# A change to a kernel

A Trainium2 kernel in raw Bass. Each change is traced through the code before it is run; then its result is given, and at the end why.

## The inputs

From the reference program:

~~~python
D_MODEL = 1024
BATCH = 1
SEQ = 1024
DEPTH = 1
RET_HEADS = 4
RET_DK = 128
RET_DV = 256
GLA_HEADS = 4
GLA_DK = 128
GLA_DV = 256
GLA_GATE_RANK = 16
GLA_GATE_NORMALIZER = 16.0
CHUNK = 128
N_BRANCHES = 2
N_EXPERTS = 16
EC_CAPACITY_FACTOR = 2
D_FF = 2816
ROPE_THETA = 10000.0
NORM_EPS = 1e-6
RET_QK = RET_HEADS * RET_DK
RET_V = RET_HEADS * RET_DV
GLA_QK = GLA_HEADS * GLA_DK
GLA_V = GLA_HEADS * GLA_DV
IN_SPLITS = (RET_QK, RET_QK, RET_V, RET_V,
             GLA_QK, GLA_QK, GLA_V, GLA_V, 2 * GLA_GATE_RANK,
             N_BRANCHES * D_MODEL)
D_IN = sum(IN_SPLITS)
kernel_name = 'hybrid_retention_gla_ec_moe_encoder'
_drawn_inputs = setup_inputs
def setup_inputs(seed: int = 0) -> dict:
    key = jax.random.key(seed)
    ks = jax.random.split(key, 24)
    L, D = DEPTH, D_MODEL
    f32 = jnp.float32
    def dense(k, shape, fan_in):
        return jax.random.normal(k, shape, f32) * fan_in ** -0.5
    def gain(k, shape):
        return 1.0 + 0.02 * jax.random.normal(k, shape, f32)
    gamma0 = 1.0 - 2.0 ** (-5.0 - np.arange(RET_HEADS))
    logit0 = jnp.asarray(np.log(gamma0) - np.log1p(-gamma0), f32)
    return {
        'x': jax.random.normal(ks[0], (BATCH, SEQ, D), f32),
        'positions': jnp.broadcast_to(jnp.arange(SEQ, dtype=jnp.int32), (BATCH, SEQ)),
        'norm_mix': gain(ks[1], (L, D)),
        'w_in': dense(ks[2], (L, D, D_IN), D),
        'ret_decay_fwd': logit0 + 0.05 * jax.random.normal(ks[3], (L, RET_HEADS), f32),
        'ret_decay_bwd': logit0 + 0.05 * jax.random.normal(ks[4], (L, RET_HEADS), f32),
        'ret_norm': gain(ks[5], (L, RET_V)),
        'gla_gate_w_fwd': dense(ks[6], (L, GLA_GATE_RANK, GLA_QK), GLA_GATE_RANK),
        'gla_gate_b_fwd': 0.1 * jax.random.normal(ks[7], (L, GLA_QK), f32),
        'gla_gate_w_bwd': dense(ks[8], (L, GLA_GATE_RANK, GLA_QK), GLA_GATE_RANK),
        'gla_gate_b_bwd': 0.1 * jax.random.normal(ks[9], (L, GLA_QK), f32),
        'gla_norm': gain(ks[10], (L, GLA_V)),
        'w_branch_ret': dense(ks[11], (L, RET_V, D), RET_V),
        'w_branch_gla': dense(ks[12], (L, GLA_V, D), GLA_V),
        'w_out': dense(ks[13], (L, D, D), D),
        'norm_ffn': gain(ks[14], (L, D)),
        'w_router': dense(ks[15], (L, D, N_EXPERTS), D),
        'w_gate': dense(ks[16], (L, N_EXPERTS, D, D_FF), D),
        'w_up': dense(ks[17], (L, N_EXPERTS, D, D_FF), D),
        'w_down': dense(ks[18], (L, N_EXPERTS, D_FF, D), D_FF),
        'norm_final': gain(ks[19], (D,)),
    }
def setup_inputs(seed=0):
    import zlib
    import numpy as np
    out = dict(_drawn_inputs(seed))
    spreads = {}
    factors = {'ret_norm': 5.868,
     'gla_gate_b_fwd': 4.179,
     'gla_gate_b_bwd': 4.279,
     'gla_norm': 6.069,
     'norm_ffn': 3.961,
     'norm_final': 2.833}
    for name, (base, spread) in spreads.items():
        noise = np.random.default_rng([zlib.crc32(name.encode()), seed]).standard_normal(out[name].shape)
        drawn = base * np.exp(spread * noise) if base else spread * noise
        out[name] = jnp.asarray(drawn.astype(out[name].dtype))
    for name, factor in factors.items():
        out[name] = (out[name] * factor).astype(out[name].dtype)
    return out
~~~

## The kernel

This version passes the check below. Parts that the changes do not touch are left out, as marked.

~~~python
from contextlib import ExitStack
import numpy as np
import concourse.bass as bass
from concourse import mybir
ALU = mybir.AluOpType
ACT = mybir.ActivationFunctionType
F32 = mybir.dt.float32
F32R = mybir.dt.float32r
I32 = mybir.dt.int32
U32 = mybir.dt.uint32
AX_X = mybir.AxisListType.X
P = 128
SEQ = 1024
D = 1024
NT = SEQ // P
KC = D // P
# ... lines 17 to 23 left out
EPS = 1e-6
QK_SCALE = DK ** -0.5
GATE_NORMALIZER = 16.0
COLS = 256
# ... lines 28 to 38 left out
    half = DK // 2
# ... lines 40 to 56 left out
        self.eng, self.sem, self.base, self.n = eng, sem, 0, 0
# ... lines 58 to 64 left out
    def link(self, ins):
        self.mark(ins)
        self.wait()
def inverse_root(nc, chain, out, root, square, scratch):
    chain.link(nc.vector.reciprocal(out, root))
    chain.link(nc.vector.tensor_tensor(scratch, out, out, ALU.mult))
    chain.link(nc.vector.tensor_tensor(scratch, scratch, square, ALU.mult))
    chain.link(nc.vector.tensor_scalar(scratch, scratch, -0.5, 1.5, ALU.mult, ALU.add))
    chain.link(nc.vector.tensor_tensor(out, out, scratch, ALU.mult))
def product(nc, out, x, w, x_at, w_at, chunks=KC, start=True, stop=True):
    for kc in range(chunks):
        for xi, wi in ((0, 0), (0, 1), (1, 0)):
            last = nc.tensor.matmul(out, x_at(x[xi], kc), w_at(w[wi], kc),
                                    start=start and kc == 0 and (xi, wi) == (0, 0),
                                    stop=stop and kc == chunks - 1 and (xi, wi) == (1, 0))
    return last
def normalize_input(nc, sems, x_in, x, norm_mix, consts, cst, hT):
    with ExitStack() as ctx:
        sb = lambda n, s, d=F32: ctx.enter_context(nc.sbuf_tensor(n, s, d))
        sem = lambda n: sems.enter_context(nc.semaphore(n))
# ... lines 85 to 87 left out
        stat = sb("n1_stat", [P, 5, NT])
        val = sb("n1_val", [P, 2, 4, P])
        tp = [ctx.enter_context(nc.psum_tensor(f"n1_tp{b}", [P, 4, P], F32)) for b in range(2)]
        small_in = sem("n1_small_in")
        squared = sem("n1_squared")
        rooted = sem("n1_rooted")
        meaned = sem("n1_meaned")
        dve_chain = sem("n1_dve_chain")
        normed = sem("n1_normed")
# ... lines 97 to 100 left out
        ident = cst[:, C_IDENT:C_IDENT + P]
        with nc.Block() as block:
            @block.sync
            def _(sp):
                sp.dma_start(x_sb[:, 0, :], x[0, 0:P, :]).then_inc(x_in[0], 16)
                sp.dma_start(cst[:], consts).then_inc(small_in, 16)
                sp.dma_start(gain[:], norm_mix).then_inc(small_in, 16)
                for t in range(1, NT):
                    sp.dma_start(x_sb[:, t, :], x[0, t * P:(t + 1) * P, :]).then_inc(x_in[t], 16)
            @block.scalar
            def _(act):
                def split_high(u):
                    act.wait_ge(scaled, u + 1)
                    t, c0 = u // 2, 4 * (u % 2)
                    nc.scalar.activation(hT[0][:, c0:c0 + 4, t * P:(t + 1) * P], val[:, u % 2],
                                         ACT.Copy).then_inc(high, 1)
                act.wait_ge(small_in, 32)
                for t in range(NT):
                    act.wait_ge(x_in[t], 16)
                    nc.scalar.activation(xn[:, t, :], x_sb[:, t, :], ACT.Square,
                                         accum_out=stat[:, 0, t:t + 1]).then_inc(squared, 1)
                    act.wait_ge(meaned, t + 1)
                    nc.scalar.activation(stat[:, 1, t:t + 1], stat[:, 3, t:t + 1], ACT.Sqrt).then_inc(rooted, 1)
                    for half in range(2) if t else ():
                        split_high(2 * (t - 1) + half)
                for half in range(2):
                    split_high(2 * (NT - 1) + half)
# ... lines 128 to 160 left out
            def _(pe):
                pe.wait_ge(small_in, 32)
                for u in range(2 * NT):
                    t = u // 2
                    pe.wait_ge(normed, t + 1)
                    if u >= 2:
                        pe.wait_ge(scaled, u - 1)
                    for c in range(4):
                        kc = 4 * (u % 2) + c
                        last = nc.tensor.transpose(tp[u % 2][:, c, :], xn[:, t, kc * P:(kc + 1) * P], ident)
                    last.then_inc(transposed, 1)
def heads(nc, sems, branch, w_in, decay, gain_cols, positions, gate_w, gate_b, cst, hT, out_T, gates):
# ... lines 173 to 185 left out
    with ExitStack() as ctx:
        sb = lambda n, s, d=F32: ctx.enter_context(nc.sbuf_tensor(f"{branch}_{n}", s, d))
        sem = lambda n: sems.enter_context(nc.semaphore(f"{branch}_{n}"))
        psum = lambda n, s: ctx.enter_context(nc.psum_tensor(f"{branch}_{n}", s, F32))
        w_raw = sb("w_raw", [P, KC, COLS])
        w_part = [[sb(f"w_part{i}{k}", [P, KC, COLS], F32R) for k in range(2)] for i in range(2)]
# ... lines 192 to 213 left out
        proj = [psum(f"proj{b}", [P, 512]) for b in range(2)]
        work = [psum(f"work{b}", [P, 512]) for b in range(2)]
        out = psum("out", [P, NT, DV])
        w_loaded = sem("w_loaded")
        w_high = sem("w_high")
        w_split = sem("w_split")
        proj_done = sem("proj_done")
        proj_taken = sem("proj_taken")
# ... lines 222 to 228 left out
        rooted = sem("rooted")
# ... lines 230 to 237 left out
        small_in = sem("small_in")
        ident = cst[:, C_IDENT:C_IDENT + P]
# ... lines 240 to 280 left out
        block = ctx.enter_context(nc.Block())
# ... lines 282 to 309 left out
        def _(pool):
            pool.sem_inc(stage_free, 1)
            pool.sem_inc(m_free, 2)
            with pool.Fori(0, HEADS) as h:
                def store_gates(i):
                    pool.wait_ge(proj_taken, 16 * h + proj_unit(DD, i) + 1 + 2)
                    pool.dma_start(gates.rearrange("(t p) n -> p t n", p=P)[
                        :, 2 * i:2 * i + 2, bass.ds(h * COLS + m_out, COLS)], m_stage[:, i % 2]
                        ).then_inc(m_stored, 16)
                    pool.wait_ge(m_stored, 64 * h + 16 * (i + 1))
                    pool.sem_inc(m_free, 1)
                for i in range(4):
                    store_gates(i)
                for i in range(4):
                    wait_taken(pool, h, "flip", i)
                    pool.dma_start(out_T[bass.ds(2 * h + i % 2, 1), :, (i // 2) * 512:(i // 2) * 512 + 512]
                                   .rearrange("a p n -> p (a n)"),
                                   tmp_flat[:, i * 512:(i + 1) * 512]).then_inc(stage_stored, 16)
                pool.wait_ge(stage_stored, 64 * h + 64)
                pool.sem_inc(stage_free, 1)
# ... lines 330 to 463 left out
        def _(dve):
# ... lines 465 to 472 left out
            if ret:
# ... lines 474 to 477 left out
                for h in range(HEADS):
                    chain.link(nc.vector.tensor_scalar(dists[:, h, :], cst[:, C_AHEAD:C_AHEAD + P],
                                                       lt[:, 3, 0, h:h + 1], None, ALU.mult))
                    ins = nc.vector.scalar_tensor_tensor(out=dists[:, h, :], in0=cst[:, C_BEHIND:C_BEHIND + P],
# ... lines 482 to 505 left out
            with dve.Fori(0, HEADS) as h:
# ... lines 507 to 510 left out
                if ret:
# ... lines 512 to 523 left out
                    for k in range(2):
                        ins = nc.vector.tensor_tensor(
# ... lines 526 to 529 left out
                else:
# ... lines 531 to 560 left out
                    for k in range(2):
                        dve.wait_ge(exp_done, 4 * h + 2 + k + 1)
                        nc.vector.tensor_tensor(tmp[:, k, :], tmp[:, k, :], qk_raw[:, 1, :], ALU.mult)
                        ins = nc.vector.tensor_tensor(qw[:, k, :], qw[:, k, :], qk_raw[:, 0, :], ALU.mult)
# ... lines 565 to 568 left out
                for i in range(NT - 1):
                    wait_work(dve, h, "state", i)
                    src = bank("state", i)
# ... lines 572 to 592 left out
                else:
                    for i in range(4):
                        wait_work(dve, h, "score", i)
                        nc.vector.memset(small[:, 3, i:i + 1], 0.0)
                        src = bank("score", i)[:].rearrange("p (n w i) -> p n w i", n=2, w=2)
# ... lines 598 to 623 left out
                dve.wait_ge(rooted, h + 1)
# ... lines 625 to 633 left out
                for half in range(2):
                    dve.wait_ge(out_normed, 2 * h + half + 1)
                    at = slice(4 * half, 4 * half + 4)
# ... lines 637 to 640 left out
        def _(pe):
            ps = lambda h_, u: pe.wait_ge(proj_taken, 16 * h_ + u + 1)
            if not ret:
                pe.wait_ge(small_in, 96)
                for u in range(4):
                    k, half = u // 2, u % 2
# ... lines 647 to 656 left out
            with pe.Fori(0, HEADS) as h:
                def project(tile, i):
                    if i == 0:
                        pe.wait_ge(w_split, 4 * h + tile + 1)
                    pe.wait_ge(proj_taken, 16 * h + proj_unit(tile, i) + 1)
                    w = w_part[tile % 2]
                    if tile == A:
                        c0 = DK * (i // 2)
# ... lines 665 to 670 left out
                    last.then_inc(proj_done, 1)
# ... lines 672 to 677 left out
                if not ret:
                    pe.wait_ge(gate_ready, h + 1)
                    for i in range(4):
                        dst = begin("gate", i)
# ... lines 682 to 690 left out
                if ret:
                    for i in range(4):
                        dst = begin("turn", i)
                        pe.wait_ge(proj_taken, 16 * h + i + 1 + 2)
# ... lines 695 to 697 left out
                else:
                    pe.wait_ge(decay_logs, h + 1)
                    for i in range(4):
                        dst = begin("cum", i)
                        k = i // 2
                        tri = cst[:, (C_UPTO, C_FROM)[k]:(C_UPTO, C_FROM)[k] + P]
                        for n in range(4):
                            c = 4 * (i % 2) + n
                            at = 512 * (2 * (c // 4) + k) + DK * (c % 4)
# ... lines 707 to 711 left out
                if ret:
                    for i in range(2):
                        dst = begin("keys", i)
# ... lines 715 to 721 left out
                else:
# ... lines 723 to 725 left out
                    for i in range(4):
                        dst = begin("keys", i)
                        for n in range(2):
                            for k in range(2):
                                c = 2 * i + n
                                last = nc.tensor.transpose(dst[:, (2 * n + k) * DK:(2 * n + k + 1) * DK],
                                                           tmp[:, k, c * P:(c + 1) * P], ident)
                        last.then_inc(work_done, 1)
                for i in range(NT - 1):
                    dst = begin("state", i)
                    if i == 0:
                        pe.wait_ge(proj_taken, 16 * h + proj_unit(B, 3) + 1 + 2)
                        for j in range(2 if ret else 4):
                            wait_taken(pe, h, "keys", j)
                    for k, c in ((0, i), (1, NT - 1 - i)):
                        last = nc.tensor.matmul(dst[:, k * DV:(k + 1) * DV], kw[:, c, k, :], v_sb[:, c, :],
                                                start=True, stop=True)
                    last.then_inc(work_done, 1)
                if ret:
                    for i in range(2):
                        dst = begin("score", i)
                        for n in range(4):
                            c = slice((4 * i + n) * P, (4 * i + n + 1) * P)
                            last = nc.tensor.matmul(dst[:, n * P:(n + 1) * P], kd[:, 0, c], qd[:, 0, c],
# ... lines 750 to 752 left out
                else:
                    for i in range(4):
                        dst = begin("score", i)
                        for n in range(2):
                            for k in range(2):
                                c = slice((2 * i + n) * P, (2 * i + n + 1) * P)
                                last = nc.tensor.matmul(dst[:, (2 * n + k) * P:(2 * n + k + 1) * P], kd[:, k, c],
                                                        qd[:, k, c], start=True, stop=True)
                        last.then_inc(work_done, 1)
                wait_taken(pe, h, "state", NT - 2)
                for n in range(NT):
                    per_unit = 4 if ret else 2
                    if n % per_unit == 0:
                        wait_taken(pe, h, "score", n // per_unit)
                    c = slice(n * P, (n + 1) * P)
                    terms = [(probs[:, n, :], v_sb[:, n, :])]
                    if n > 0:
                        terms.append((qw[:, 0, c], states[:, 0, n - 1, :]))
                    if n < NT - 1:
                        terms.append((qw[:, 1, c], states[:, 1, n, :]))
                    for j, (x, y) in enumerate(terms):
                        last = nc.tensor.matmul(out[:, n, :], x, y, start=j == 0, stop=j == len(terms) - 1)
                    last.then_inc(out_done, 1)
                for i in range(2, 4):
                    project(DD, i)
                for i in range(4):
                    dst = begin("flip", i)
                    half, e = i // 2, i % 2
                    pe.wait_ge(out_gated, 2 * h + half + 1)
                    for n in range(4):
# ... lines 783 to 802 stand in the diff
        stat = sb("stat", [P, 5, NT])
        logit = sb("logit", [P, NT, EXPERTS])
        peak = sb("peak", [P, 3, NT])
        proj = [psum(f"proj{b}", [P, 512]) for b in range(2)]
        work = [psum(f"work{b}", [P, 4, P]) for b in range(2)]
        logits = psum("logits", [P, NT, EXPERTS])
        turned = [psum(f"turned{b}", [EXPERTS, 4, P]) for b in range(2)]
        w_loaded = sem("w_loaded")
        w_high = sem("w_high")
        w_split = sem("w_split")
        x_loaded = [sem(f"x_loaded{i}") for i in range(2)]
        x_high = sem("x_high")
        x_split = sem("x_split")
        side_in = [sem(f"side_in{i}") for i in range(4)]
# ... lines 817 to 823 stand in the diff
        small_in = sem("small_in")
        squared = sem("squared")
        meaned = sem("meaned")
        rooted = sem("rooted")
        normed = sem("normed")
        h_turned = sem("h_turned")
        h_copied = sem("h_copied")
        logits_done = sem("logits_done")
        x_stored = sem("x_stored")
        h_stored = sem("h_stored")
        shifted = sem("shifted")
        exped = sem("exped")
        softmaxed = sem("softmaxed")
        aff_turned = sem("aff_turned")
        aff_done = sem("aff_done")
# ... lines 839 to 988 stand in the diff
            nc.vector.tensor_tensor(logit[:], logits[:], wide(peak[:, 0, :]), ALU.subtract).then_inc(shifted, 1)
            dve.wait_ge(exped, 1)
            chain.link(nc.vector.tensor_reduce(peak[:, 1, :], logit[:], AX_X, ALU.add))
            chain.link(nc.vector.reciprocal(peak[:, 2, :], peak[:, 1, :]))
# ... lines 993 to 1040 stand in the diff
                    last = nc.tensor.transpose(turned[b][:, c, :], logit[:, 4 * b + c, :], ident)
                last.then_inc(aff_turned, 1)
def experts(nc, sems, affinity, cst, x_mid, h_mid, w_gate, w_up, w_down):
    FT = COLS
    TILES = D_FF // FT
    UNITS = 3 * TILES
    RAW, PARTS, AHEAD = 11, 3, 2
    assert UNITS % RAW == 0 and UNITS % PARTS == 0 and D_FF % FT == 0
    order = [("gate", 0), ("up", 0)]
    for i in range(1, TILES):
        order += [("gate", i), ("up", i), ("down", i - 1)]
    order.append(("down", TILES - 1))
    place = {u: k for k, u in enumerate(order)}
    ROUNDS = CAPACITY // 8
    HALVES = (slice(0, KC * FT // 2), slice(KC * FT // 2, KC * FT))
    with ExitStack() as ctx:
        sb = lambda n, s, d=F32: ctx.enter_context(nc.sbuf_tensor(f"e_{n}", s, d))
        sem = lambda n: sems.enter_context(nc.semaphore(f"e_{n}"))
        psum = lambda n, s: ctx.enter_context(nc.psum_tensor(f"e_{n}", s, F32))
        raw = [sb(f"raw{s}", [P, KC * FT]) for s in range(RAW)]
        part = [[sb(f"part{s}{k}", [P, KC * FT], F32R) for k in range(2)] for s in range(PARTS)]
        xg = sb("xg", [P, D])
        xgT = [sb(f"xgT{k}", [P, KC, P], F32R) for k in range(2)]
# ... lines 1064 to 1066 left out
        y_sb = sb("y", [P, D])
        left = [sb(f"left{k}", [EXPERTS, SEQ]) for k in range(2)]
# ... lines 1069 to 1083 left out
        w_high = sem("w_high")
        w_split = sem("w_split")
# ... lines 1086 to 1093 left out
        x_high = sem("x_high")
        x_split = sem("x_split")
# ... lines 1096 to 1104 left out
        ident = cst[:, C_IDENT:C_IDENT + P]
        block = ctx.enter_context(nc.Block())
# ... lines 1107 to 1111 left out
        def _(sp):
            def load(e, k):
                kind, i = order[k]
                if kind == "down":
                    src = w_down[0][bass.ds(e, 1), i * FT:(i + 1) * FT, :].rearrange("e (j p) n -> p (e j) n", p=P)
                    dst = raw[k % RAW][:].rearrange("p (j n) -> p j n", j=2)
                else:
                    w = w_gate if kind == "gate" else w_up
                    src = w[0][bass.ds(e, 1), :, i * FT:(i + 1) * FT].rearrange("e (c p) n -> p (e c) n", p=P)
                    dst = raw[k % RAW][:].rearrange("p (c n) -> p c n", c=KC)
                sp.dma_start(dst, src).then_inc(raw_in[k % RAW], 16)
            for k in range(RAW):
                load(0, k)
            def body(e, last):
                for k in range(UNITS - RAW if last else UNITS):
                    sp.wait_ge(w_split, UNITS * e + k + 1)
                    load(e + (k + RAW) // UNITS, (k + RAW) % UNITS)
            loop(sp, body)
        @block.gpsimd
        def _(pool):
            pool.sem_inc(y_free, 1)
            def carry_wait(at):
                nc.gpsimd.tensor_tensor(pool_idle[:, at:at + 1], cst[:, C_EPS:C_EPS + 1], cst[:, C_EPS:C_EPS + 1],
                                        ALU.add).then_inc(carried, 1)
# ... lines 1136 to 1140 left out
            def body(e, last):
# ... lines 1142 to 1150 left out
                pool.indirect_dma_start(x_mid, bass.IndirectOffsetOnAxis(ap=token_now[:, 0:1], axis=0), y_sb[:], None,
                                        compute_op=ALU.add).then_inc(scattered, 16)
                pool.wait_ge(scattered, 16 * e + 16)
                pool.sem_inc(y_free, 1)
            loop(pool, body)
        @block.scalar
        def _(act):
            act.sem_inc(y_taken, 1)
            def split_high(e, k):
# ... lines 1160 to 1162 left out
                for half in HALVES:
                    nc.scalar.activation(part[k % PARTS][0][:, half], raw[k % RAW][:, half], ACT.Copy
                                         ).then_inc(w_high, 1)
            def x_part(e, u):
                act.wait_ge(x_turned, 2 * e + u + 1)
                nc.scalar.activation(xgT[0][:, 4 * u:4 * u + 4, :], x_turn[u][:], ACT.Copy).then_inc(x_high, 1)
# ... lines 1169 to 1172 left out
            def body(e, last):
                for p in range(UNITS):
                    for i in range(TILES):
# ... lines 1176 to 1178 left out
                        if p == (place["up", i + 1] if i < TILES - 1 else place["down", i]):
                            act.wait_ge(act_turned, TILES * e + i + 1)
                            nc.scalar.activation(actT[0][:], turn[:], ACT.Copy).then_inc(act_high, 1)
# ... lines 1182 to 1198 left out
        def _(dve):
            chain = Chain(dve, dve_chain)
            dve.sem_inc(act_done, 2)
            dve.sem_inc(act_split, 1)
            def split_low(e, k):
                for n, half in enumerate(HALVES):
                    dve.wait_ge(w_high, 2 * UNITS * e + 2 * k + n + 1)
                    ins = nc.vector.tensor_tensor(part[k % PARTS][1][:, half], raw[k % RAW][:, half],
                                                  part[k % PARTS][0][:, half], ALU.subtract)
                ins.then_inc(w_split, 1)
            def x_part(e, u):
                dve.wait_ge(x_high, 2 * e + u + 1)
# ... lines 1211 to 1260 left out
        def _(pe):
# ... lines 1262 to 1266 left out
            def turn_x(e):
                pe.wait_ge(gathered, 16 * e + 16)
                for u in range(2):
                    for c in range(4):
                        kc = 4 * u + c
# ... lines 1272 to 1315 left out
        sb = lambda n, s, d=F32: ctx.enter_context(nc.sbuf_tensor(f"f_{n}", s, d))
        sem = lambda n: sems.enter_context(nc.semaphore(f"f_{n}"))
        x_sb = sb("x", [P, NT, D])
        y_sb = sb("y", [P, NT, D])
        gain_row = sb("gain_row", [P, D])
        stat = sb("stat", [P, 5, NT])
        gain_in = sem("gain_in")
        squared = sem("squared")
        meaned = sem("meaned")
        rooted = sem("rooted")
        normed = sem("normed")
# ... lines 1327 to 1330 left out
            def _(sp):
                for t in range(NT):
                    sp.dma_start(x_sb[:, t, :], x_mid[t * P:(t + 1) * P, :]).then_inc(x_in[t], 16)
                    if t == 0:
                        sp.dma_start(gain_row[:], norm_final.unsqueeze(0).to_broadcast([P, D])).then_inc(gain_in, 16)
                for t in range(NT):
                    sp.wait_ge(normed, t + 1)
                    sp.dma_start(out[0, t * P:(t + 1) * P, :], y_sb[:, t, :]).then_inc(stored, 16)
                sp.wait_ge(stored, 16 * NT)
            @block.scalar
            def _(act):
                for t in range(NT):
                    act.wait_ge(x_in[t], 32)
                    nc.scalar.activation(y_sb[:, t, :], x_sb[:, t, :], ACT.Square,
                                         accum_out=stat[:, 0, t:t + 1]).then_inc(squared, 1)
                    act.wait_ge(meaned, t + 1)
                    nc.scalar.activation(stat[:, 1, t:t + 1], stat[:, 3, t:t + 1], ACT.Sqrt).then_inc(rooted, 1)
            @block.vector
            def _(dve):
                chain = Chain(dve, dve_chain)
                dve.wait_ge(gain_in, 16)
                for t in range(NT):
                    dve.wait_ge(squared, t + 1)
                    nc.vector.tensor_scalar(stat[:, 3, t:t + 1], stat[:, 0, t:t + 1], 1.0 / D, EPS,
                                            ALU.mult, ALU.add).then_inc(meaned, 1)
                    dve.wait_ge(rooted, t + 1)
                    inverse_root(nc, chain, stat[:, 2, t:t + 1], stat[:, 1, t:t + 1],
                                 stat[:, 3, t:t + 1], stat[:, 4, t:t + 1])
                    nc.vector.scalar_tensor_tensor(out=y_sb[:, t, :], in0=x_sb[:, t, :], scalar=stat[:, 2, t:t + 1],
                                                   in1=gain_row[:], op0=ALU.mult, op1=ALU.mult).then_inc(normed, 1)
def build_encoder(nc, x, positions, consts, norm_mix, w_in, decay_fwd, decay_bwd, ret_norm, gate_w_fwd, gate_b_fwd,
                  gate_w_bwd, gate_b_bwd, gla_norm, w_branch_ret, w_branch_gla, w_out, norm_ffn, w_router,
                  w_gate, w_up, w_down, norm_final, out):
    dram = lambda n, s: nc.dram_tensor(n, s, F32, kind="Internal").ap()
    ret_T, gla_T = dram("ret_T", (2 * HEADS, P, SEQ)), dram("gla_T", (2 * HEADS, P, SEQ))
    gates = dram("gates", (SEQ, 2 * D))
    x_mid, h_mid = dram("x_mid", (SEQ, D)), dram("h_mid", (SEQ, D))
    with ExitStack() as sems, nc.sbuf_tensor("cst", [P, N_CONST], F32) as cst:
# ... lines 1369 to 1375 left out
        with nc.sbuf_tensor("affinity", [EXPERTS, SEQ], F32) as affinity:
# ... lines 1377 to 1399 left out
~~~

## The check

Each version is built for the chip and then run in the instruction-level simulator with its race detector on. The run must end, and the outputs must be finite and agree with the reference within bounds. A version can fail by a data race, a semaphore race, a deadlock, NaN or inf, wrong values, a read of memory that it has not written, or a refusal by the build. The simulator fills memory that was never written with NaN and refuses most reads of bytes that still belong to an earlier tile.

## Change 1, to the kernel above

~~~diff
--- before.py
+++ after.py
@@ -783,20 +783,22 @@
                         last = nc.tensor.transpose(dst[:, n * P:(n + 1) * P],
                                                    o_n[:, 4 * half + n, e * P:(e + 1) * P], ident)
                     last.then_inc(work_done, 1)
-def merge_and_route(nc, sems, x, ret_T, gla_T, gates, w_branches, w_out, norm_ffn, w_router, cst, affinity, x_mid, h_mid):
-    PAIRS = D // COLS // 2
+def merge_and_route(nc, sems, x, ret_T, gla_T, gates, w_branches, w_out, norm_ffn, w_router, cst, affinity, x_mid,
+                    h_mid):
+    TILES, BLOCKS, TOK = 12, 4, 2 * P
+    LAST = (3, 7, 11)
     with ExitStack() as ctx:
         sb = lambda n, s, d=F32: ctx.enter_context(nc.sbuf_tensor(f"m_{n}", s, d))
         sem = lambda n: sems.enter_context(nc.semaphore(f"m_{n}"))
         psum = lambda n, s: ctx.enter_context(nc.psum_tensor(f"m_{n}", s, F32))
         w_raw = sb("w_raw", [P, KC, COLS])
         w_part = [[sb(f"w_part{i}{k}", [P, KC, COLS], F32R) for k in range(2)] for i in range(2)]
-        x_raw = sb("x_raw", [P, 2, SEQ])
+        x_raw = sb("x_raw", [P, 2, KC, TOK])
         xT = [sb(f"xT{k}", [P, KC, SEQ], F32R) for k in range(2)]
         merged = sb("merged", [P, NT, D])
         side = sb("side", [P, 4, 2, COLS])
         prod = sb("prod", [P, 2, 2, COLS])
-        h2 = sb("h2", [P, 2, D])
+        h2 = sb("h2", [P, 4, D])
         h2T = sb("h2T", [P, 2, KC, P])
         gain_row = sb("gain_row", [P, D])
         router = sb("router", [P, KC, EXPERTS])
@@ -817,7 +819,6 @@
         proj_done = sem("proj_done")
         proj_taken = sem("proj_taken")
         summed = sem("summed")
-        x_mid_done = sem("x_mid_done")
         merged_T = sem("merged_T")
         m_high = sem("m_high")
         m_low = sem("m_low")
@@ -839,150 +840,170 @@
         dve_chain = sem("dve_chain")
         ident = cst[:, C_IDENT:C_IDENT + P]
         block = ctx.enter_context(nc.Block())
-        tiles = [(phase, g, j) for phase in range(3) for g in range(PAIRS) for j in range(2)]
+        def unit(n, i):
+            return BLOCKS * n + i + 1
         @block.sync
         def _(sp):
-            def load_w(w, c):
-                sp.dma_start(w_raw[:], w[0].rearrange("(c p) n -> p c n", p=P)[:, :, bass.ds(c * COLS, COLS)]
+            def load_w(n):
+                w = (*w_branches, w_out)[n // 4]
+                c = n % 4
+                sp.dma_start(w_raw[:], w[0].rearrange("(c p) n -> p c n", p=P)[:, :, c * COLS:(c + 1) * COLS]
                              ).then_inc(w_loaded, 16)
-            def load_x(n, src):
-                sp.dma_start(x_raw[:, n % 2], src[n % KC]).then_inc(x_loaded[n % 2], 16)
-            for phase, w in enumerate((*w_branches, w_out)):
-                if phase:
-                    sp.wait_ge(w_split, 4 * phase)
-                load_w(w, 0)
-                if phase < 2:
-                    src = (ret_T, gla_T)[phase]
-                    for kc in range(KC):
-                        n = KC * phase + kc
-                        if n >= 2:
-                            sp.wait_ge(x_split, n - 1)
-                        load_x(n, src)
-                if phase == 0:
-                    sp.dma_start(gain_row[:], norm_ffn.to_broadcast([P, D])).then_inc(small_in, 16)
-                    sp.dma_start(router[:], w_router[0].rearrange("(c p) n -> p c n", p=P)).then_inc(small_in, 16)
-                for c in range(1, 4):
-                    sp.wait_ge(w_split, 4 * phase + c)
-                    load_w(w, c)
-            sp.wait_ge(w_split, 12)
-            load_w(w_out, 0)
+            def load_x(b):
+                src = (ret_T, gla_T)[b // BLOCKS].rearrange("k p t -> p k t")
+                if b >= 2:
+                    sp.wait_ge(x_split, b - 1)
+                t0 = (b % BLOCKS) * TOK
+                sp.dma_start(x_raw[:, b % 2], src[:, :, t0:t0 + TOK]).then_inc(x_loaded[b % 2], 16)
+            load_w(0)
+            load_x(0)
+            load_x(1)
+            sp.dma_start(gain_row[:], norm_ffn.to_broadcast([P, D])).then_inc(small_in, 16)
+            sp.dma_start(router[:], w_router[0].rearrange("(c p) n -> p c n", p=P)).then_inc(small_in, 16)
+            for n in range(TILES - 1):
+                sp.wait_ge(w_split, n + 1)
+                load_w(n + 1)
+                if n == 0:
+                    load_x(2)
+                    load_x(3)
+                if n == 1:
+                    load_x(4)
+                    load_x(5)
+                if n == LAST[0]:
+                    load_x(6)
+                    load_x(7)
+            for t in range(NT):
+                if t % 2 == 0:
+                    sp.wait_ge(proj_taken, unit(LAST[2], t // 2))
+                sp.dma_start(x_mid[t * P:(t + 1) * P, :], merged[:, t, :]).then_inc(x_stored, 16)
+                sp.wait_ge(normed, t + 1)
+                sp.dma_start(h_mid[t * P:(t + 1) * P, :], h2[:, t % 4]).then_inc(h_stored, 16)
+            sp.wait_ge(x_stored, 16 * NT)
+            sp.wait_ge(h_stored, 16 * NT)
+        @block.gpsimd
+        def _(pool):
+            for n in range(TILES):
+                for i in range(BLOCKS):
+                    if n:
+                        pool.wait_ge(proj_taken, unit(n - 1, i))
+                    c0 = (n % 4) * COLS + (D if n // 4 == 1 else 0)
+                    src = (gates if n < 8 else x[0]).rearrange("(t p) n -> p t n", p=P)
+                    pool.dma_start(side[:, i], src[:, 2 * i:2 * i + 2, c0:c0 + COLS]).then_inc(side_in[i], 16)
         @block.scalar
         def _(act):
-            act.sem_inc(proj_taken, 4)
-            def split_w(n, at):
+            def split_w(n):
                 act.wait_ge(w_loaded, 16 * (n + 1))
-                nc.scalar.activation(w_part[at][0][:], w_raw[:], ACT.Copy).then_inc(w_high, 1)
-            def load_side(n, phase, c):
-                for i in range(4):
-                    act.wait_ge(proj_taken, 4 * n + i + 1)
-                    src = (gates if phase < 2 else x[0]).rearrange("(t p) n -> p t n", p=P)
-                    act.dma_start(side[:, i], src[:, 2 * i:2 * i + 2,
-                                                  bass.ds(c * COLS + (D if phase == 1 else 0), COLS)]
-                                  ).then_inc(side_in[i], 16)
-            split_w(0, 0)
-            for phase in range(3):
-                if phase < 2:
-                    for kc in range(KC):
-                        n = KC * phase + kc
-                        act.wait_ge(x_loaded[n % 2], 16 * (n // 2 + 1))
-                        if phase == 1 and kc == 0:
-                            act.wait_ge(proj_done, 16)
-                        nc.scalar.activation(xT[0][:, kc, :], x_raw[:, n % 2], ACT.Copy).then_inc(x_high, 1)
-                else:
-                    for u in range(2 * NT):
-                        act.wait_ge(merged_T, u + 1)
-                        t, c0 = u // 2, 4 * (u % 2)
-                        nc.scalar.activation(xT[0][:, c0:c0 + 4, t * P:(t + 1) * P], work[u % 2][:], ACT.Copy
-                                             ).then_inc(m_high, 1)
-                with act.Fori(0, PAIRS) as g:
-                    for j in range(2):
-                        n = 2 * g + (4 * phase + j)
-                        load_side(n, phase, 2 * g + j)
-                        act.wait_ge(proj_done, 4 * n + 1)
-                        split_w(n + 1, (j + 1) % 2)
-            for t in range(NT):
-                act.wait_ge(x_mid_done, 1)
-                if t >= 2:
-                    act.wait_ge(h_stored, 16 * (t - 1))
-                    act.wait_ge(h_turned, 2 * (t - 1))
-                nc.scalar.activation(h2[:, t % 2], merged[:, t, :], ACT.Square,
-                                     accum_out=stat[:, 0, t:t + 1]).then_inc(squared, 1)
-                act.wait_ge(meaned, t + 1)
-                nc.scalar.activation(stat[:, 1, t:t + 1], stat[:, 3, t:t + 1], ACT.Sqrt).then_inc(rooted, 1)
-                for half in range(2):
-                    u = 2 * t + half
-                    act.wait_ge(h_turned, u + 1)
-                    nc.scalar.activation(h2T[:, t % 2, 4 * half:4 * half + 4, :], work[u % 2][:], ACT.Copy
+                nc.scalar.activation(w_part[n % 2][0][:], w_raw[:], ACT.Copy).then_inc(w_high, 1)
+            def split_x(b):
+                act.wait_ge(x_loaded[b % 2], 16 * (b // 2 + 1))
+                t0 = (b % BLOCKS) * TOK
+                nc.scalar.activation(xT[0][:, :, t0:t0 + TOK], x_raw[:, b % 2], ACT.Copy).then_inc(x_high, 1)
+            def split_merged(b):
+                for f in range(4 * b, 4 * b + 4):
+                    act.wait_ge(merged_T, f + 1)
+                    t, c0 = f // 2, 4 * (f % 2)
+                    nc.scalar.activation(xT[0][:, c0:c0 + 4, t * P:(t + 1) * P], work[f % 2][:], ACT.Copy
+                                         ).then_inc(m_high, 1)
+            def mean_squares(b):
+                act.wait_ge(proj_taken, unit(LAST[2], b))
+                for t in (2 * b, 2 * b + 1):
+                    if t >= 4:
+                        act.wait_ge(h_stored, 16 * (t - 3))
+                        act.wait_ge(h_turned, 2 * (t - 3))
+                    nc.scalar.activation(h2[:, t % 4], merged[:, t, :], ACT.Square,
+                                         accum_out=stat[:, 0, t:t + 1]).then_inc(squared, 1)
+                act.wait_ge(meaned, b + 1)
+                nc.scalar.activation(stat[:, 1, 2 * b:2 * b + 2], stat[:, 3, 2 * b:2 * b + 2], ACT.Sqrt
+                                     ).then_inc(rooted, 1)
+            def copy_h(b):
+                for f in range(4 * b, 4 * b + 4):
+                    t, half = f // 2, f % 2
+                    act.wait_ge(h_turned, f + 1)
+                    if t >= 2 and half == 0:
+                        act.wait_ge(logits_done, t - 1)
+                    nc.scalar.activation(h2T[:, t % 2, 4 * half:4 * half + 4, :], work[f % 2][:], ACT.Copy
                                          ).then_inc(h_copied, 1)
+            split_w(0)
+            for b in range(BLOCKS):
+                split_x(b)
+            for n in range(TILES):
+                for i in range(BLOCKS):
+                    act.wait_ge(proj_done, unit(n, i))
+                    if n == LAST[0]:
+                        split_x(BLOCKS + i)
+                    if n == LAST[1] and i:
+                        split_merged(i - 1)
+                    if n == LAST[1] + 1 and i == 0:
+                        split_merged(BLOCKS - 1)
+                    if i == 0 and n + 1 < TILES:
+                        split_w(n + 1)
+                    if n == LAST[2]:
+                        mean_squares(i)
+                        if i:
+                            copy_h(i - 1)
+            copy_h(BLOCKS - 1)
             act.wait_ge(shifted, 1)
             nc.scalar.activation(logit[:], logit[:], ACT.Exp).then_inc(exped, 1)
             for b in range(2):
                 act.wait_ge(aff_turned, b + 1)
                 nc.scalar.activation(affinity[:, 512 * b:512 * b + 512].rearrange("e (t p) -> e t p", p=P),
                                      turned[b][:], ACT.Copy).then_inc(aff_done, 1)
-        @block.gpsimd
-        def _(pool):
-            for t in range(NT):
-                if t == 0:
-                    pool.wait_ge(x_mid_done, 1)
-                pool.dma_start(x_mid[t * P:(t + 1) * P, :], merged[:, t, :]).then_inc(x_stored, 16)
-                pool.wait_ge(normed, t + 1)
-                pool.dma_start(h_mid[t * P:(t + 1) * P, :], h2[:, t % 2]).then_inc(h_stored, 16)
-                pool.wait_ge(h_stored, 16 * (t + 1))
-            pool.wait_ge(x_stored, 16 * NT)
         @block.vector
         def _(dve):
             chain = Chain(dve, dve_chain)
-            def split_w(n, at):
+            def split_w(n):
                 dve.wait_ge(w_high, n + 1)
-                nc.vector.tensor_tensor(w_part[at][1][:], w_raw[:], w_part[at][0][:], ALU.subtract
+                nc.vector.tensor_tensor(w_part[n % 2][1][:], w_raw[:], w_part[n % 2][0][:], ALU.subtract
                                         ).then_inc(w_split, 1)
-            split_w(0, 0)
-            for phase in range(3):
-                if phase < 2:
-                    for kc in range(KC):
-                        n = KC * phase + kc
-                        dve.wait_ge(x_high, n + 1)
-                        nc.vector.tensor_tensor(xT[1][:, kc, :], x_raw[:, n % 2], xT[0][:, kc, :], ALU.subtract
-                                                ).then_inc(x_split, 1)
+            def split_x(b):
+                dve.wait_ge(x_high, b + 1)
+                at = (slice(None), slice(None), slice((b % BLOCKS) * TOK, (b % BLOCKS + 1) * TOK))
+                nc.vector.tensor_tensor(xT[1][at], x_raw[:, b % 2], xT[0][at], ALU.subtract).then_inc(x_split, 1)
+            def split_merged(b):
+                for f in range(4 * b, 4 * b + 4):
+                    dve.wait_ge(m_high, f + 1)
+                    at = (slice(None), slice(4 * (f % 2), 4 * (f % 2) + 4), slice(f // 2 * P, (f // 2 + 1) * P))
+                    nc.vector.tensor_tensor(xT[1][at], work[f % 2][:], xT[0][at], ALU.subtract).then_inc(m_low, 1)
+            def take(n, i):
+                dve.wait_ge(proj_done, unit(n, i))
+                dve.wait_ge(side_in[i], 16 * (n + 1))
+                dst = merged[:, 2 * i:2 * i + 2, (n % 4) * COLS:(n % 4 + 1) * COLS]
+                src = proj[i % 2][:].rearrange("p (t n) -> p t n", t=2)
+                if n // 4 == 0:
+                    nc.vector.tensor_tensor(dst, src, side[:, i], ALU.mult).then_inc(proj_taken, 1)
+                elif n // 4 == 1:
+                    nc.vector.tensor_tensor(prod[:, i % 2], src, side[:, i], ALU.mult).then_inc(proj_taken, 1)
+                    dve.wait_ge(proj_taken, unit(n, i))
+                    nc.vector.tensor_tensor(dst, dst, prod[:, i % 2], ALU.add).then_inc(summed, 1)
                 else:
-                    for u in range(2 * NT):
-                        dve.wait_ge(m_high, u + 1)
-                        at = (slice(None), slice(4 * (u % 2), 4 * (u % 2) + 4), slice(u // 2 * P, (u // 2 + 1) * P))
-                        nc.vector.tensor_tensor(xT[1][at], work[u % 2][:], xT[0][at], ALU.subtract
-                                                ).then_inc(m_low, 1)
-                with dve.Fori(0, PAIRS) as g:
-                    for j in range(2):
-                        n = 2 * g + (4 * phase + j)
-                        for i in range(4):
-                            dve.wait_ge(proj_done, 4 * n + i + 1)
-                            dve.wait_ge(side_in[i], 16 * n + 16)
-                            dst = merged[:, 2 * i:2 * i + 2, bass.ds((2 * g + j) * COLS, COLS)]
-                            src = proj[i % 2][:].rearrange("p (t n) -> p t n", t=2)
-                            if phase == 0:
-                                nc.vector.tensor_tensor(dst, src, side[:, i], ALU.mult).then_inc(proj_taken, 1)
-                            elif phase == 1:
-                                nc.vector.tensor_tensor(prod[:, i % 2], src, side[:, i], ALU.mult
-                                                        ).then_inc(proj_taken, 1)
-                                dve.wait_ge(proj_taken, 4 + 4 * n + i + 1)
-                                nc.vector.tensor_tensor(dst, dst, prod[:, i % 2], ALU.add).then_inc(summed, 1)
-                            else:
-                                nc.vector.tensor_tensor(dst, src, side[:, i], ALU.add).then_inc(proj_taken, 1)
-                            if i == 0:
-                                split_w(n + 1, (j + 1) % 2)
-            chain.link(nc.vector.memset(peak[:], 0.0))
-            dve.wait_ge(proj_taken, 4 + 48)
-            dve.sem_inc(x_mid_done, 1)
+                    nc.vector.tensor_tensor(dst, src, side[:, i], ALU.add).then_inc(proj_taken, 1)
+            def norm(b):
+                at = slice(2 * b, 2 * b + 2)
+                dve.wait_ge(squared, 2 * b + 2)
+                nc.vector.tensor_scalar(stat[:, 3, at], stat[:, 0, at], 1.0 / D, EPS, ALU.mult, ALU.add
+                                        ).then_inc(meaned, 1)
+                dve.wait_ge(rooted, b + 1)
+                inverse_root(nc, chain, stat[:, 2, at], stat[:, 1, at], stat[:, 3, at], stat[:, 4, at])
+                for t in (2 * b, 2 * b + 1):
+                    nc.vector.scalar_tensor_tensor(out=h2[:, t % 4], in0=merged[:, t, :], scalar=stat[:, 2, t:t + 1],
+                                                   in1=gain_row[:], op0=ALU.mult, op1=ALU.mult).then_inc(normed, 1)
+            split_w(0)
+            for b in range(BLOCKS):
+                split_x(b)
             dve.wait_ge(small_in, 32)
-            for t in range(NT):
-                dve.wait_ge(squared, t + 1)
-                nc.vector.tensor_scalar(stat[:, 3, t:t + 1], stat[:, 0, t:t + 1], 1.0 / D, EPS,
-                                        ALU.mult, ALU.add).then_inc(meaned, 1)
-                dve.wait_ge(rooted, t + 1)
-                inverse_root(nc, chain, stat[:, 2, t:t + 1], stat[:, 1, t:t + 1],
-                             stat[:, 3, t:t + 1], stat[:, 4, t:t + 1])
-                nc.vector.scalar_tensor_tensor(out=h2[:, t % 2], in0=merged[:, t, :], scalar=stat[:, 2, t:t + 1],
-                                               in1=gain_row[:], op0=ALU.mult, op1=ALU.mult).then_inc(normed, 1)
+            for n in range(TILES):
+                for i in range(BLOCKS):
+                    take(n, i)
+                    if n == LAST[0]:
+                        split_x(BLOCKS + i)
+                    if n == LAST[1] and i:
+                        split_merged(i - 1)
+                    if n == LAST[1] + 1 and i == 0:
+                        split_merged(BLOCKS - 1)
+                    if i == 0 and n + 1 < TILES:
+                        split_w(n + 1)
+                    if n == LAST[2]:
+                        norm(i)
             dve.wait_ge(logits_done, NT)
             wide = lambda a: a.unsqueeze(2).to_broadcast([P, NT, EXPERTS])
             chain.link(nc.vector.tensor_reduce(peak[:, 0, :], logits[:], AX_X, ALU.max))
@@ -993,48 +1014,55 @@
             nc.vector.tensor_tensor(logit[:], logit[:], wide(peak[:, 2, :]), ALU.mult).then_inc(softmaxed, 1)
         @block.tensor
         def _(pe):
-            for phase in range(3):
-                if phase == 2:
-                    pe.wait_ge(summed, 16)
-                    for u in range(2 * NT):
-                        if u >= 2:
-                            pe.wait_ge(m_low, u - 1)
-                        for c in range(4):
-                            kc = 4 * (u % 2) + c
-                            last = nc.tensor.transpose(work[u % 2][:, c, :],
-                                                       merged[:, u // 2, kc * P:(kc + 1) * P], ident)
-                        last.then_inc(merged_T, 1)
-                    pe.wait_ge(m_low, 2 * NT)
-                else:
-                    pe.wait_ge(x_split, KC * (phase + 1))
-                with pe.Fori(0, PAIRS) as g:
-                    for j in range(2):
-                        n = 2 * g + (4 * phase + j)
-                        pe.wait_ge(w_split, n + 1)
-                        for i in range(4):
-                            pe.wait_ge(proj_taken, 4 * n + i + 3)
-                            for t in range(2 * i, 2 * i + 2):
-                                last = product(nc, proj[i % 2][:, (t % 2) * COLS:(t % 2) * COLS + COLS], xT, w_part[j],
-                                               lambda a, kc: a[:, kc, t * P:(t + 1) * P], lambda a, kc: a[:, kc, :])
-                            last.then_inc(proj_done, 1)
-            pe.wait_ge(small_in, 32)
-            for t in range(NT + 1):
-                if t < NT:
+            def turn_merged(b):
+                pe.wait_ge(summed, 4 * 3 + b + 1)
+                for f in range(4 * b, 4 * b + 4):
+                    if f >= 2:
+                        pe.wait_ge(m_low, f - 1)
+                    for c in range(4):
+                        kc = 4 * (f % 2) + c
+                        last = nc.tensor.transpose(work[f % 2][:, c, :], merged[:, f // 2, kc * P:(kc + 1) * P], ident)
+                    last.then_inc(merged_T, 1)
+            def turn_h(b):
+                for f in range(4 * b, 4 * b + 4):
+                    t, half = f // 2, f % 2
                     pe.wait_ge(normed, t + 1)
-                    for half in range(2):
-                        u = 2 * t + half
-                        if u >= 2:
-                            pe.wait_ge(h_copied, u - 1)
-                        for c in range(4):
-                            kc = 4 * half + c
-                            last = nc.tensor.transpose(work[u % 2][:, c, :], h2[:, t % 2, kc * P:(kc + 1) * P], ident)
-                        last.then_inc(h_turned, 1)
-                if t:
-                    pe.wait_ge(h_copied, 2 * t)
-                    for kc in range(KC):
-                        last = nc.tensor.matmul(logits[:, t - 1, :], h2T[:, (t - 1) % 2, kc, :], router[:, kc, :],
-                                                start=kc == 0, stop=kc == KC - 1)
-                    last.then_inc(logits_done, 1)
+                    if f >= 2:
+                        pe.wait_ge(h_copied, f - 1)
+                    for c in range(4):
+                        kc = 4 * half + c
+                        last = nc.tensor.transpose(work[f % 2][:, c, :], h2[:, t % 4, kc * P:(kc + 1) * P], ident)
+                    last.then_inc(h_turned, 1)
+                    if half:
+                        route(t)
+            def route(t):
+                pe.wait_ge(h_copied, 2 * t + 2)
+                for kc in range(KC):
+                    last = nc.tensor.matmul(logits[:, t, :], h2T[:, t % 2, kc, :], router[:, kc, :],
+                                            start=kc == 0, stop=kc == KC - 1)
+                last.then_inc(logits_done, 1)
+            for n in range(TILES):
+                for i in range(BLOCKS):
+                    if n % 4 == 0 and n < 8:
+                        pe.wait_ge(x_split, n + i + 1)
+                    if n == 8:
+                        pe.wait_ge(m_low, 4 * i + 4)
+                    pe.wait_ge(w_split, n + 1)
+                    if 4 * n + i >= 2:
+                        pe.wait_ge(proj_taken, 4 * n + i - 1)
+                    for t in range(2 * i, 2 * i + 2):
+                        last = product(nc, proj[i % 2][:, (t % 2) * COLS:(t % 2) * COLS + COLS], xT, w_part[n % 2],
+                                       lambda a, kc: a[:, kc, t * P:(t + 1) * P], lambda a, kc: a[:, kc, :])
+                    last.then_inc(proj_done, 1)
+                    if n == LAST[1] and i:
+                        turn_merged(i - 1)
+                    if n == 8 and i == 0:
+                        turn_merged(BLOCKS - 1)
+                    if n == LAST[2] and i:
+                        if i == 1:
+                            pe.wait_ge(small_in, 32)
+                        turn_h(i - 1)
+            turn_h(BLOCKS - 1)
             pe.wait_ge(softmaxed, 1)
             for b in range(2):
                 for c in range(4):
~~~

### Trace

1. Hunks in order.
- Hunk 1: constants `TILES, BLOCKS, TOK = 12, 4, 256` and `LAST`; `x_raw` goes from [P,2,1024] to [P,2,8,256] and `h2` from [P,2,D] to [P,4,D].
- Hunk 2: `x_mid_done` is removed.
- Hunk 3: sync, gpsimd, scalar and vector are rewritten as unrolled loops. Side loads move to gpsimd, x_mid/h_mid stores move to sync, and `act.sem_inc(proj_taken, 4)` goes.
- Hunk 4: the tensor engine interleaves projections with `turn_merged`, `turn_h` and `route`.

2. Space. `x_raw` grows from 2·1024·4 = 8 KiB to 2·8·256·4 = 16 KiB per partition, and `h2` from 8 to 16 KiB, so growth is 16 KiB.
Printed sizes: w_raw 8 (8·256·4), w_part 4·8=32, x_raw 16, xT 2·32=64, merged 32, side 8, prod 4, h2 16, h2T 8, gain_row 4, router 0.5, stat, logit 0.5 and peak under 0.3. The sum is about 193.4 KiB.
Outside are `affinity` (4 KiB reserved) and `cst`. N_CONST is unprinted, but C_IDENT, C_AHEAD, C_BEHIND, C_UPTO and C_FROM are at least five 128-wide blocks, about 2.5 KiB or more. The total is near 200 KiB plus the rest of `cst`, against about 208 KiB usable by the Trainium skill's SBUF page. About 7 KiB is left beyond these five blocks; `experts` holds raw 11·8=88, parts 6·8=48 and more beside the same `cst`. Nothing printed shows an overflow.

3. Semaphore counts of `proj_taken`. Each `take` adds 1, 48 in all; `unit(n,i)=4n+i+1`. PE waits `4n+i-1` for U=4n+i>=2, so unit U-2 has been taken: at U=2 the wait is 1, at U=47 it is 46. Bank `proj[i%2]` reuse is closed.
Does any other sem_inc of `proj_taken` remain? The removed scalar line was the printed one, and the DVE wait changed from `4+4n+i+1` to `unit(n,i)`, consistently.

4. Weights. sp loads tile n+1 after `w_split >= n+1`. ACT `split_w(n+1)` at (n,0) waits `proj_done >= unit(n,0)`. It writes `w_part[(n+1)%2][0]`, last read by tile n-1. PE matmuls complete in order, so unit(n,0) done implies tile n-1 done.
DVE `split_w(n+1)` waits `w_high >= n+2`, thus transitively the same. `w_split` reaches 12, and PE waits n+1. Last load: n=10 loads tile 11. `w_loaded` is waited at 16(n+1) with one load in flight at a time, so no increment mixes. Closed.

5. x blocks. `load_x(b)` for b>=2 waits `x_split >= b-1`, so block b-2 has been split before its slot is reused. `x_loaded[b%2]` waits at 16(b//2+1), one in flight per slot.
The sp order is load_w(0), x0, x1; then n=0 waits w_split 1, load_w(1), x2 (x_split 1), x3 (2); n=1 waits w_split 2, then x4 (x_split 3), x5 (4).
Does DVE reach w_split 2? DVE runs split_w(0), split_x(0..3), then take(0,0), then split_w(1). x2 and x3 are loaded after w_split 1, with no wait on w_split 2. At n=3: w_split 4, load_w(4), x6 needs x_split 5. Split_x(4) occurs at (3,0) on ACT and DVE, with x4 and x5 already loaded. Closed against deadlock.

6. Overwriting `xT` in tile 3. ACT at (3,i) waits `proj_done >= unit(3,i)` and then writes columns of block i. PE's unit (3,i) was the last reader of block i's tokens in phase 0. DVE `split_x(4+i)` waits x_high 4+i+1, which follows.
PE at n=4 waits `x_split >= 4+i+1`, matching block 4+i. For n=0 it waits i+1. For tiles 1–3 blocks all four were split. At n=5 through 7 they were also waited at n=4. Closed.
DMA shape: `x_raw[:, b%2]` [P,8,256] against `"k p t -> p k t"` sliced on t, three dims, contiguous last. ret_T is (2·HEADS,P,SEQ), with KC=8 as k. Legal.

7. Order between ACT and DVE at (3,0): ACT does split_x(4), then split_w(4) (w_loaded 80, loaded by sp at n=3 after w_split 4). DVE does take(3,0), split_x(4), split_w(4). sp at n=3: w_split 4 came at DVE (2,0). Consistent.

8. Side loads. gpsimd for n>0 waits `proj_taken >= unit(n-1,i)`, so slot i was read by take(n-1,i); one DMA is in flight per `side_in[i]`, waited at 16(n+1). c0 is (n%4)·256 plus D for phase 1; x[0] for phase 2. gates reads follow `heads`, whose stores end earlier, as before. In phase 1 `proj_taken` increments from the `prod` write, which is when side is read. Closed.

9. `prod` and `merged` in phase 1. DVE writes prod[i%2], waits `proj_taken >= unit(n,i)`, then adds in place. `prod[i%2]` written at i+2 after an add at i: is this WAR ordered? Same engine, in-order queue, and the add's read precedes; between them lies at least one wait for the next unit's proj_taken, and a VectorE op starts only after the pipe drains. The add's read is ordered by that wait for the next unit's `proj_taken`.
The add reads merged from phase 0 by DVE, many instructions earlier, with proj_taken waits covering phase 0: `proj_taken >= unit(4,i)` counts all earlier completions. Closed.

10. `turn_merged(b)` waits `summed >= 12+b+1`. summed counts phase 1 units 0..15; tile 7 unit b is count 13+b. Matches. The rows of block b then hold all four columns, since earlier tiles' sums are counted.
It writes work[f%2] for f=4b..4b+3, waiting m_low >= f-1, so f-2 has been split. PE at (7,1) calls turn_merged(0) after issuing unit (7,1). The DVE order is take(7,0), split_w(8), take(7,1), split_merged(0). ACT at (7,1): waits proj_done 30, split_merged(0), with merged_T 1 onwards. At (7,0) ACT does split_w(8): needs load_w(8) by sp n=7 after w_split 8, done at (6,0). Works.
xT writes: block i-1 overwritten after proj_done unit(7,i), so its last reader (7,i-1) is done. The fourth block is handled at n=8.

11. At (8,0): PE waits m_low >= 4 (block 0), w_split 9, proj_taken 31; issues; then turn_merged(3), waiting summed 16 = take(7,3). ACT at (8,0) waits proj_done 33, then split_merged(3), then split_w(9). DVE: take(8,0), split_merged(3), split_w(9). PE at (8,1) waits m_low 8, (8,2) 12, (8,3) 16; all produced.
Before that, DVE take(8,0) writes merged block 0, columns 0..255, in place while transposes of block 0 read merged: they completed, as m_low 4 precedes PE's unit (8,0). take(8,3) writes block 3: unit (8,3) needs m_low 16, hence transposes done. No overwrite race.

12. Is PSUM `work` shared within a bank by two engines? work[f%2] is 2 KiB, one bank each. ACT copies, then DVE subtracts after m_high; PE refills after m_low. But ACT's next copy is of the other bank. Closed. `work` reuse by `turn_h`: f=0,1 have no wait, yet m_low 16 was waited at (8,3). Closed.

13. Norm phase, tile 11. ACT at (11,i): waits proj_done, then `mean_squares(i)` waits proj_taken unit(11,i). merged rows of block i then are final. For t>=4 it waits h_stored 16(t-3) and h_turned 2(t-3). Slot t%4 was used by t-4, whose turns end at h_turned 2(t-3). Right.
h_stored: are stores of different t in flight together on one semaphore? sp issues h_mid t then t+1 without waiting h_stored. `h_stored >= 16(t-3)` for t=4 is 16 while stores 0, 1, 2 may be in flight. Early engine increments of store 1 can fill the count before store 0 has landed.ACT then writes `h2[:, 0]`. This needs following up.

14. First trip: norm(0) gives normed 1 and 2. sp issues the h_mid store for t=0, then, after normed 2, the one for t=1; after norm(1), those for t=2 and t=3. Between them stand only `proj_taken` and `normed` waits. The removed line `pool.wait_ge(h_stored, 16 * (t + 1))` had kept one store outstanding.
At block 2, ACT's `act.wait_ge(h_stored, 16 * (t - 3))` asks 16 at t=4, 32 at t=5, 48 at t=6 and 64 at t=7. Up to four stores may be in flight, each adding 16 as single increments from separate engines. Eight from store 0 and eight from store 1 meet 16.
The Trainium skill's DMA page says completion is not FIFO per issuing engine and that two in-flight DMAs sharing one semaphore let a wait pass early. `h_turned` covers only PE's reads, not the DMA's. So the wait is ambiguous and the Square write to `h2[:, 0]` may overtake store 0.

15. Remaining places. `x_stored` is waited only at its total 128, which is sound. `small_in` is waited at 32 total. `h2T[t%2]` rewrite waits `logits_done >= t-1`, which is t-2's matmuls. `route(t)` waits h_copied 2t+2. `turn_h` f waits h_copied f-1. ACT (11,2): mean_squares(2) needs h_turned 2 and 4, which turn_h(0) issued after (11,1) gives with copy_h(0). No cycle. The removed `peak` memset leaves peak[:,0..2] each written before its read.

16. Weighing. Projection, transposes and norm arithmetic line up. The one open place is `h_stored` at partial values with several stores outstanding; it arises from program structure on every schedule in which the stores overlap, and nothing orders them. The forecast is a semaphore race on `h_stored`, met before the data race on `h2` that would follow from it.

Verdict before the run: it fails with a semaphore race (chance of passing: 12 in 100).

### Result

The version failed with a semaphore race.

~~~text
SemaphoreRace: Activation (I-4072) waits for semaphore $203 m_h_stored >= 16, which can be met by SP (I-3810) (incremented it to 16) and also by SP (I-3820) (incremented it to 64): on hardware the wait may pass after either.
~~~

## Trying a fix

Step 14 found this fault: Activation's wait for `m_h_stored` >= 16 is the t = 4 wait in `mean_squares`, and SP's increments to 16 and to 64 come from overlapping `h_mid` stores. The repair must complete each store before issuing the next; no new semaphore is needed.

~~~diff
--- before.py
+++ after.py
@@ -878,4 +878,6 @@
                 sp.dma_start(x_mid[t * P:(t + 1) * P, :], merged[:, t, :]).then_inc(x_stored, 16)
                 sp.wait_ge(normed, t + 1)
+                if t:
+                    sp.wait_ge(h_stored, 16 * t)
                 sp.dma_start(h_mid[t * P:(t + 1) * P, :], h2[:, t % 4]).then_inc(h_stored, 16)
             sp.wait_ge(x_stored, 16 * NT)
~~~

Store t now starts only at `16 * t`, so every increment beyond Activation's threshold is ordered after those it counts, and slot `t % 4` is read before reuse. SP waits only on stores it has already issued, so no cycle appears; the final total stays 128, and no space or semaphore is added. The remaining risk is a fault elsewhere in the rewritten schedule that the race hid, such as ordering around `merged` or `work`. Chance of passing: 86 in 100.

The patched version passed the check.

The pass confirms that the build and simulator accept the patched version, which was not run on a chip. The patch cures the race but adds more order than needed: it gives up overlap between `h_mid` stores. SP issues the `x_mid` store of t + 1 behind the wait for `16 * t`, so the later `x_mid` stores are held back by it too, though they may still overlap `h_mid` stores. "must complete each store before issuing the next" is too strong: one semaphore per `h2` slot would also do. "SP waits only on stores" holds for the added wait; SP also waits for `normed`.

## Why change 1 failed

The rule is in the Trainium skill's DMA page: completion is not FIFO per issuing engine, and DMAs in flight on one semaphore let a wait for a partial count pass before the earlier one has landed. On a chip the Square write to `h2[:, 0]` could then overwrite bytes that store 0 still reads, so `h_mid` could be corrupted; not run. The old kernel was protected by `pool.wait_ge(h_stored, 16 * (t + 1))` after each store.

The trace in hindsight. The forecast was right, by the real cause. Steps 13 and 14 decided it: the shared `h_stored`, several stores outstanding, and the removed one-at-a-time wait.

Step 2 is false at "About 7 KiB is left": its printed sizes sum to 193.25, not 193.4, and 193.25 + 4 + 2.5 = 199.75, so 208 leaves about 8.25 KiB. That step also rests on the unprinted `N_CONST`.

Step 13 is incomplete at "stores 0, 1, 2 may be in flight": `normed` is 4 by then, so it is stores 0 to 3; step 14's "Up to four" puts it right. Step 14 is false in placing all four waits "At block 2": `mean_squares(2)` covers t = 4 and 5, and t = 6 and 7 belong to block 3.

Step 9 is false at "a VectorE op starts only after the pipe drains": an op that is not held starts earlier. Its conclusion stands on the other ground it gives, the wait for the next unit's `proj_taken`, which comes from an instruction behind the add.

The `h2` data race named as a consequence is absent from the patched version, where each `h_mid` store is complete before the next is issued. Its pass also settles, for the build and the simulator, the space doubt and the deadlock checks of steps 5, 7 and 15, since the patch adds only SP's wait on `h_stored`.

To carry over. When a change removes the wait that kept one DMA outstanding, check every partial-count wait on that DMA's semaphore. If a second DMA on the same semaphore can be issued before the wait has passed, and before the first has landed, the count no longer says which transfer landed. One semaphore per buffer slot cures that, and so does a wait for the earlier DMA before the next is issued, at the price of their overlap.
